# A change to a kernel

A Trainium2 kernel in raw Bass. Each change is traced through the code before it is run; then its result is given, and at the end why.

## The inputs

From the reference program:

~~~python
D_MODEL = 1024
BATCH = 1
SEQ = 2048
DEPTH = 1
DEC_BATCH = 8
DEC_SEQ = 8
PAST_LEN = 16384
PAGE_SIZE = 128
D_MIX = D_MODEL
HEAD_DIM = 64
W_CONV = D_MIX // 4
W_GMLP = D_MIX // 2
W_POOL = D_MIX - W_CONV - W_GMLP
N_GMLP_HEADS = W_GMLP // HEAD_DIM
POOL_WINDOWS = (2, 4, 8, 16)
N_POOL_GROUPS = len(POOL_WINDOWS)
POOL_GROUP_DIM = W_POOL // N_POOL_GROUPS
CONV_WIDTH = 3
CONV_BUF = CONV_WIDTH - 1
POOL_BUF = max(POOL_WINDOWS) - 1
CHUNK = 128
D_FF = 4 * D_MODEL
D_IN_PROJ = 3 * W_CONV + 2 * W_GMLP + W_POOL
DEEPNORM_ALPHA = (2.0 * DEPTH) ** 0.25
DEEPNORM_BETA = (8.0 * DEPTH) ** -0.25
LN_EPS = 1e-5
kernel_name = "hymba_conv_gmlp_pool_deepnorm_adaln_step"
_drawn_inputs = setup_inputs
def setup_inputs(seed: int = 0) -> dict:
    key = jax.random.key(seed)
    ks = jax.random.split(key, 24)
    def nrm(k, shape, scale=1.0):
        return jax.random.normal(k, shape, jnp.float32) * scale
    return {
        "x_prompt": nrm(ks[0], (BATCH, SEQ, D_MODEL)),
        "x_sample": nrm(ks[1], (DEC_BATCH, DEC_SEQ, D_MODEL)),
        "c_prompt": nrm(ks[2], (BATCH, D_MODEL)),
        "c_sample": nrm(ks[3], (DEC_BATCH, D_MODEL)),
        "state_conv": nrm(ks[4], (DEPTH, DEC_BATCH, CONV_BUF, W_CONV)),
        "state_pool": nrm(ks[5], (DEPTH, DEC_BATCH, POOL_BUF, W_POOL)),
        "w_ada": nrm(ks[6], (DEPTH, D_MODEL, 6 * D_MODEL), 0.5 * D_MODEL ** -0.5),
        "b_ada": nrm(ks[7], (DEPTH, 6 * D_MODEL), 0.01),
        "w_in": nrm(ks[8], (DEPTH, D_MODEL, D_IN_PROJ), D_MODEL ** -0.5),
        "conv_w": nrm(ks[9], (DEPTH, CONV_WIDTH, W_CONV), CONV_WIDTH ** -0.5),
        "sgu_g": 1.0 + nrm(ks[10], (DEPTH, W_GMLP), 0.1),
        "sgu_b": nrm(ks[11], (DEPTH, W_GMLP), 0.01),
        "w_s": nrm(ks[12], (DEPTH, N_GMLP_HEADS, CHUNK, CHUNK), CHUNK ** -0.5),
        "b_s": 1.0 + nrm(ks[13], (DEPTH, N_GMLP_HEADS, CHUNK), 0.1),
        "pool_w": nrm(ks[14], (DEPTH, N_POOL_GROUPS, POOL_GROUP_DIM, POOL_GROUP_DIM), POOL_GROUP_DIM ** -0.5),
        "pool_scale": 1.0 + nrm(ks[15], (DEPTH, W_POOL), 0.1),
        "w_out": nrm(ks[16], (DEPTH, D_MIX, D_MODEL), DEEPNORM_BETA * D_MIX ** -0.5),
        "ln1_g": 1.0 + nrm(ks[17], (DEPTH, D_MODEL), 0.1),
        "ln1_b": nrm(ks[18], (DEPTH, D_MODEL), 0.01),
        "w_up": nrm(ks[19], (DEPTH, D_MODEL, D_FF), D_MODEL ** -0.5),
        "w_down": nrm(ks[20], (DEPTH, D_FF, D_MODEL), DEEPNORM_BETA * D_FF ** -0.5),
        "ln2_g": 1.0 + nrm(ks[21], (DEPTH, D_MODEL), 0.1),
        "ln2_b": nrm(ks[22], (DEPTH, D_MODEL), 0.01),
    }
def setup_inputs(seed=0):
    import zlib
    import numpy as np
    out = dict(_drawn_inputs(seed))
    spreads = {}
    factors = {'b_ada': 3.207,
     'sgu_b': 5.525,
     'b_s': 4.395,
     'pool_scale': 8.0,
     'ln1_b': 5.796,
     'ln2_b': 5.699}
    for name, (base, spread) in spreads.items():
        noise = np.random.default_rng([zlib.crc32(name.encode()), seed]).standard_normal(out[name].shape)
        drawn = base * np.exp(spread * noise) if base else spread * noise
        out[name] = __import__('jax').numpy.asarray(drawn.astype(out[name].dtype))
    for name, factor in factors.items():
        out[name] = (out[name] * factor).astype(out[name].dtype)
    return out
~~~

## The kernel

This version passes the check below. Parts that the changes do not touch are left out, as marked.

~~~python
from contextlib import ExitStack
import concourse.bass as bass
from concourse import mybir
F32 = mybir.dt.float32
F32R = mybir.dt.float32r
I32 = mybir.dt.int32
ACT = mybir.ActivationFunctionType
ALU = mybir.AluOpType
P = 128
D = 1024
KD = D // P
SEQ = 2048
GT = 512
SUPERS = SEQ // GT
NB, DT = 8, 8
ST = NB * DT
W_CONV, W_GMLP, W_POOL = 256, 512, 256
FF = 4 * D
HEADS = 8
HALF = D // 2
COL_B, COL_C, COL_X = 0, W_CONV, 2 * W_CONV
COL_U = 3 * W_CONV
COL_V = COL_U + W_GMLP
COL_P = COL_V + W_GMLP
CONV_BUF, POOL_BUF = 2, 15
# ... lines 26 to 30 left out
SLOTS = 4
# ... lines 32 to 37 left out
LAST = ALL_BLOCKS - 1
# ... lines 39 to 59 left out
SLAB = {x: MLP0 + n for n, x in enumerate(MLP_ORDER)}
# ... lines 61 to 90 left out
V_BANK = [4, 5, 6, 7, 3]
# ... lines 92 to 107 left out
TAB_ROWS = [6 * KD, KD, KD, W_GMLP // P, W_POOL // P, 3 * W_CONV // P]
TAB = [sum(TAB_ROWS[0:i]) for i in range(len(TAB_ROWS) + 1)]
# ... lines 110 to 117 left out
def tokens(t):
    return slice(P * t, P * t + rows_of(t))
# ... lines 120 to 171 left out
def decoder_layer_kernel(nc, x_prompt, x_sample, c_prompt, c_sample, state_conv, state_pool,
                         w_ada, b_ada, w_in, conv_w, sgu_g, sgu_b, w_s, b_s, pool_w, pool_scale,
                         w_out, ln1_g, ln1_b, w_up, w_down, ln2_g, ln2_b,
# ... lines 175 to 177 left out
    with ctx:
        ctx.enter_context(nc.allow_non_contiguous_dma(reason="small tables turned by the DMA, once"))
        def sb(name, shape, dt=F32):
            return ctx.enter_context(nc.sbuf_tensor(name, shape, dt))
        def sem(name):
            return ctx.enter_context(nc.semaphore(name))
# ... lines 184 to 197 left out
        v_rows1 = at("mixer", "v_rows1", [P, W_GMLP])
        wsT = at("mixer", "wsT", [P, HEADS, P])
        wsS = at("mixer", "wsS", [P, HEADS, ST])
# ... lines 201 to 220 left out
        w_s_rows = nc.alloc_sbuf_tensor_at("w_s_rows", [P, D], F32, offset=mix0 + 16 * D)
        prep = nc.alloc_sbuf_tensor_at("prep", [P, 2, D], F32, offset=mix0 + 20 * D)
        c_rows = nc.alloc_sbuf_tensor_at("c_rows", [P, D], F32, offset=mix0 + 28 * D)
        xt = sb("xt", [P, 5, D])
        acc = sb("acc", [P, 5, D])
        ident = sb("ident", [P, P])
# ... lines 227 to 229 left out
        gs = sb("gs", [P, D])
        htmp = sb("htmp", [P, 2, GT + ST])
        invw = sb("invw", [P, 2])
        invtab = sb("invtab", [P, 2, 16])
        zcarry = sb("zcarry", [P, 2, CONV_BUF])
        pcarry = sb("pcarry", [P, 2, POOL_BUF])
        zstate = sb("zstate", [P, 2, NB * CONV_BUF])
        pstate = sb("pstate", [P, 2, NB * POOL_BUF])
        st = sb("st", [P, 5, 2, 6])
        sel = sb("sel", [P, 1 + NB])
        tabs = sb("tabs", [P, TAB[-1]])
        biasT, sgu_gT, pscale = (tabs[:, TAB[i]:TAB[i + 1]] for i in (0, 3, 4))
        lnT = tabs[:, TAB[1]:TAB[3]].rearrange("p (i k) -> p i k", i=2)
        convw = tabs[:, TAB[5]:].rearrange("p (w c) -> p c w", c=2)
        ln_now = (sb("mv", [P, 5, 2]), sb("rstd", [P, 5]), sb("rtmp", [P, 5]))
        ln_end = (sb("mv_end", [P, 5, 2]), sb("rstd_end", [P, 5]), sb("rtmp_end", [P, 5]))
        ps = ctx.enter_context(nc.psum_tensor("ps", [P, 8, 512], F32))
# ... lines 247 to 253 left out
        zp_ = scratch(CONV_BUF + GT)
        zs_ = scratch(NB * (CONV_BUF + DT)).rearrange("p (b n) -> p b n", b=NB)
        pp_ = scratch(POOL_BUF + GT)
        psm = scratch(NB * (POOL_BUF + DT)).rearrange("p (b n) -> p b n", b=NB)
        bufA = scratch(GT + ST)
        bufB = scratch(GT + ST)
        zlast = scratch(2 * (CONV_BUF + NB * CONV_BUF)).rearrange("p (c n) -> p c n", c=2)
        plast = scratch(2 * (POOL_BUF + NB * POOL_BUF)).rearrange("p (c n) -> p c n", c=2)
        x0_tile = [acc[:, 4, :], xs[:, 1, :], g1row[:, :], xs[:, 0, :]]
        fold = pstate[:, 0, 0:ST]
        next_rows = [gs[:, :], xt[:, 4, :], rows[:, LN_G, :], rows[:, LN_B, :]]
        mix_buf = [xt[:, 4, :], gs[:, :]]
        sample_sums = pair_sums[:, :, :].rearrange("p k n -> p (k n)")
        sums_of = [lambda i: acc[:, 4, HALF * i:HALF * i + HALF],
                   lambda i: more_sums[:, 0, HALF * i:HALF * i + HALF],
                   lambda i: more_sums[:, 1, HALF * i:HALF * i + HALF],
                   lambda i: acc[:, 2 + i, 0:HALF], lambda i: acc[:, 2 + i, HALF:],
                   lambda i: acc[:, i, HALF:], lambda i: acc[:, i, 0:HALF]]
        STATES = [(o_conv_p[0, 0], CONV_BUF, 0), (o_conv_s[0].rearrange("b r c -> (b r) c"), NB * CONV_BUF, 1),
                  (o_pool_p[0, 0], POOL_BUF, 2), (o_pool_s[0].rearrange("b r c -> (b r) c"), NB * POOL_BUF, 3)]
        s_c = sem("s_c")
        s_pre = sem("s_pre")
        s_tab = sem("s_tab")
        s_tT = sem("s_tT")
        gate_in = sem("gate_in")
        xs_in = sem("xs_in")
        x0_loaded = sem("x0_loaded")
        ada_in = [sem(f"ada_in{i}") for i in range(8)]
        ada_mm = sem("ada_mm")
        ada_row = sem("ada_row")
        ada_tr = sem("ada_tr")
        ada_T = sem("ada_T")
        ada_rows_in = [sem(f"ada_rows_in{i}") for i in range(2)]
        ada_out = [sem(f"ada_out{i}") for i in range(2)]
        s_biasT = sem("s_biasT")
        s_sel = sem("s_sel")
        x0_tr = sem("x0_tr")
        s_mod2 = sem("s_mod2")
        s_corner = sem("s_corner")
        s_fence = sem("s_fence")
        s_cT = sem("s_cT")
        s_ident = sem("s_ident")
        xs_split = sem("xs_split")
        xs_tr = sem("xs_tr")
        s_silu = sem("s_silu")
        s_prepe = sem("s_prepe")
        s_prep = sem("s_prep")
        s_pool0 = sem("s_pool0")
        s_pret = sem("s_pret")
# ... lines 303 to 394 left out
        def ada_part(u):
            return gs[:, ADA_COLS * (u % 2):ADA_COLS * (u % 2) + ADA_COLS]
        def ada_rows(u, n=1 + NB):
            return gs[0:n, ADA_COLS * (2 + u // 2 % 2):ADA_COLS * (2 + u // 2 % 2) + ADA_COLS]
# ... lines 399 to 404 left out
        def v_place(t, nt):
            return v_rows1[0:rows_of(t), :] if t == 4 else v_rows4[:, t, 0:W_GMLP]
# ... lines 407 to 410 left out
        def _(sp):
            def ada_weights(u):
                if u >= 6:
                    sp.wait_ge(ada_mm, 4 * (u - 5 if u < ADA_FIRST else u - 1))
                sp.dma_start(ada_buffer(u), w_ada_v[:, :, ada_col(u):ada_col(u) + ADA_COLS]
                             ).then_inc(ada_in[u % 8], 16)
            def ada_rows_load(u):
                if is_gate(u):
                    if gate_turn(u) == 0:
                        sp.wait_ge(s_ident, 1)
                    if gate_turn(u) >= 2:
                        sp.wait_ge(ada_out[u // 2 % 2], 16 * (gate_turn(u) // 2))
                    sp.dma_start(ada_rows(u), bcast(b_ada[0, ada_col(u):ada_col(u) + ADA_COLS], 1 + NB)
                                 ).then_inc(ada_rows_in[u // 2 % 2], 16)
            def ada_rows_out(u):
                if is_gate(u):
                    sp.wait_ge(ada_T, u + 1)
                    sp.dma_start(mod_rows[:, ada_col(u):ada_col(u) + ADA_COLS], ada_rows(u)
                                 ).then_inc(ada_out[u // 2 % 2], 16)
            def ada_piece(u):
# ... lines 431 to 452 stand in the diff
                for g in range(4):
                    q, c = 64 * (g % 2), g // 2
                    sp.dma_start(prep[q:q + 64, 0, P * c + q:P * c + q + 64], pool_w[0, g]).then_inc(s_corner, 16)
                sp.wait_ge(s_pret, 1)
                for b in range(NB):
                    sp.dma_start(prep[DT * b:DT * b + DT, 0, 2 * P:2 * P + HEADS * ST].rearrange(
                                     "p (h i) -> p h i", h=HEADS)[:, :, DT * b:DT * b + DT],
                                 prep[0:DT, 1, :].rearrange("p (h i) -> p h i", h=HEADS)[:, :, 0:DT]
                                 ).then_inc(s_corner, 16)
            def slab(g, free=True):
                slot = g % RAW
                if free:
                    sp.wait_ge(lo_done, g - RAW + 1)
                if g < MLP0:
                    n = g % MIX_SLABS
                    if n < SLAB_FM:
                        src, k = w_in_v[:, 2 * n:2 * n + 2, COL_V:COL_V + W_GMLP], 2
                    elif n < SLAB_O:
                        col = FM_COLS[n - SLAB_FM]
                        src, k = w_in_v[:, :, col:col + P], KD
                    else:
                        h, pair = (n - SLAB_O) // 4, O_PAIRS[(n - SLAB_O) % 4]
                        src, k = w_out_v[:, pair[0]:pair[0] + 2, HALF * h:HALF * h + HALF], 2
                    dst = raw[:, slot, :].rearrange("p (k n) -> p k n", k=k)
                else:
# ... lines 478 to 480 left out
                    if kind == "U":
                        dst = dst.rearrange("p (k n) -> p k n", k=KD)
                        src = w_up_v[:, :, P * (4 * k + i):P * (4 * k + i) + P]
                    elif kind == "P":
                        src = w_down_v[:, 4 * k + i, :]
                    elif B >= T1:
                        src = w_mix[B - T1, k]
                    else:
                        dst = dst.rearrange("p (q n) -> p q n", q=2)
                        col = HALF if B == B22 else 0
                        src = w_pair_v[:, k, :, 0 if B == B11 else 1, col:col + HALF]
                sp.dma_start(dst, src).then_inc(raw_loaded[slot], 16)
                if g < MLP0:
                    weight_mix(g)
            def mix_view(c):
                b, q, h = c // 4, c // 2 % 2, c % 2
                return b, q, slice(Q * h, Q * h + Q)
            def weight_mix(g):
                for c, (after, buf) in enumerate(MIX_JOBS):
                    turn = [x for _, x in MIX_JOBS[0:c]].count(buf)
                    b, q, cols = mix_view(c)
                    if g == after + 2:
                        sp.wait_ge(mix_made, c + 1)
                        sp.dma_start(w_mix[:, b, :, HALF * q + cols.start:HALF * q + cols.stop].rearrange(
                                         "k p n -> p k n"),
                                     mix_buf[buf].rearrange("p (k n) -> p k n", k=4)).then_inc(mix_stored[buf], 16)
                for c, (after, buf) in enumerate(MIX_JOBS):
                    turn = [x for _, x in MIX_JOBS[0:c]].count(buf)
                    b, q, cols = mix_view(c)
                    if g == after:
# ... lines 511 to 516 left out
                        for i in range(2):
                            sp.dma_start(mix_buf[buf][:, HALF * i:HALF * i + HALF].rearrange("p (d n) -> p d n", d=2),
                                         w_pair_v[:, b, q, i, :].rearrange("p (d n) -> p d n", d=2)[:, :, cols]
                                         ).then_inc(mix_in[buf], 16)
            def stage(e, t):
                if t >= 2 or e > 1:
                    sp.wait_ge(xt_tr, 4 * (e - 1) + t - 1)
                if e < SUPERS:
                    src = x_prompt[0, e * GT + P * t:e * GT + P * t + P, :]
                else:
                    src = n_rows(0, t)
                sp.dma_start(xs[:, t % 2, :], src).then_inc(stage_in[t % 2], 16)
            def load_residual(s):
                for t in range(4):
                    sp.dma_start(xt[:, t, :], x_prompt[0, s * GT + P * t:s * GT + P * t + P, :]
                                 ).then_inc(x_loaded[t], 16)
            def load_gs(which):
                for b in range(NB):
                    sp.dma_start(gs[DT * b:DT * b + DT, :],
                                 bcast(mod_rows[1 + b, which * D:which * D + D], DT)).then_inc(gs_loaded, 16)
            def store_n(s):
                for t in range(tiles_of(s)):
                    if t < 2:
                        sp.wait_ge(xn_act, 2 * s + t + 1)
                    else:
                        sp.wait_ge(xn_dve, 2 * s + t - 1)
                    sp.dma_start(n_rows(s, t), xt[0:rows_of(t), t, :]).then_inc(n_stored, 16)
            def store_y(s, t):
                if s < SUPERS - 1:
                    sp.wait_ge(y_ready, 4 * s + t + 1)
                elif t >= 3:
                    sp.wait_ge(y_pool, t - 2)
                else:
                    sp.wait_ge(y_ready, 4 * s + 3 - t)
                if t < 4:
                    dst = y_prompt[0, s * GT + P * t:s * GT + P * t + P, :]
                else:
# ... lines 554 to 563 stand in the diff
            corners()
            slab(2, free=False)
            ada_weights(6)
            ada_weights(7)
            slab(3)
            sp.dma_start(xt[0:ST, 4, :], x_sample.rearrange("b t d -> (b t) d")).then_inc(xs_in, 16)
            for half in range(2):
                sp.dma_start(gate_tab[64 * half:64 * half + 64, :, :],
                             bcast(b_s[0].rearrange("(q two) i -> two q i", two=2)[half], 64)
                             ).then_inc(gate_in, 16)
            slab(4)
            ada_piece(8)
            slab(5)
            ada_piece(9)
            slab(6)
            sp.wait_ge(x_split, 8)
            sp.dma_start(g1row[:, 0:W_GMLP], bcast(sgu_b[0], P)).then_inc(bias_in, 16)
# ... lines 581 to 604 left out
            for s in range(1, SUPERS):
                for n in range(MIX_SLABS):
# ... lines 607 to 612 left out
                    if n == 7 and s == SUPERS - 1:
# ... lines 614 to 616 left out
                        for i, row in enumerate((sgu_g, sgu_b)):
                            sp.dma_start(xs[0:ST, 1, W_GMLP * i:W_GMLP * i + W_GMLP], bcast(row[0], ST)
                                         ).then_inc(sgu_rows, 16)
                    if n == 15 and s == SUPERS - 1:
                        sp.wait_ge(v_rows, 1)
                        sp.dma_start(o_v_s[0].rearrange("b t c -> (b t) c"), gs[0:ST, 0:W_GMLP]
# ... lines 623 to 653 left out
            for n, (kind, b, i) in enumerate(MLP_ORDER):
# ... lines 655 to 658 left out
                if s == 0:
                    if (r, i) == (1, 2):
                        store_n(SUPERS - 1)
                    if (r, i) == (2, 1):
# ... lines 663 to 665 left out
                        load_ln(ln1_g, ln1_b)
                    if (r, i) == (2, 3):
                        sp.wait_ge(st_rows, 8)
                        for dst, k, q in STATES:
                            sp.dma_start(dst, gs[0:k, 2 * P * q:2 * P * q + 2 * P]).then_inc(st_stored, 16)
                else:
# ... lines 672 to 677 left out
                    if (r, i) == (4, 3):
                        sp.wait_ge(y_ready, 4 * s)
                        load_ln(ln1_g, ln1_b)
# ... lines 681 to 700 left out
        def _(pool):
# ... lines 702 to 707 left out
            step(pool.memset(gs[:, 2 * ADA_COLS:], 0.0))
            step(pool.memset(ident[:, :], 0.0))
            pool.affine_select(out=ident[:, :], in_=ident[:, :], compare_op=ALU.not_equal, fill=1.0,
# ... lines 711 to 716 left out
            for g, w in enumerate(WINDOWS):
# ... lines 718 to 722 left out
            def lo_part(g):
                pool.wait_ge(hi_done, g + 1)
                for half in range(2):
                    cols = slice(HALF * half, HALF * half + HALF)
                    ins = pool.tensor_tensor(W[:, g % SLOTS, 1, cols], raw[:, g % RAW, cols],
                                             W[:, g % SLOTS, 0, cols], ALU.subtract)
# ... lines 729 to 732 left out
            v = prep[0:ST, 0, 2 * P:2 * P + HEADS * ST].rearrange("p (h i) -> p h i", h=HEADS)
            step(pool.affine_select(out=wsS[0:ST, :, :], in_=v, compare_op=ALU.is_ge, fill=0.0,
                                    base=0, pattern=[[0, HEADS], [1, ST]], channel_multiplier=-1))
# ... lines 736 to 738 left out
            v = prep[:, 1, :].rearrange("p (h i) -> p h i", h=HEADS)
            pool.affine_select(out=wsT[:, :, :], in_=v, compare_op=ALU.is_ge, fill=0.0,
                               base=0, pattern=[[0, HEADS], [1, P]], channel_multiplier=-1).then_inc(s_prep, 1)
            def gate_acc(s, t):
                pool.wait_ge(sums_ready, 2 * s + (1 if t >= 2 else 2))
                for half in range(2):
                    cols = slice(HALF * half, HALF * half + HALF)
                    a = acc[:, t, cols]
                    ins = pool.tensor_tensor(a, a, rows[:, G2_ROW, cols], ALU.mult)
# ... lines 748 to 755 left out
            def end_rows(t, n):
# ... lines 757 to 760 left out
                for half in range(2):
                    cols = slice(HALF * half, HALF * half + HALF)
                    pool.tensor_tensor(x[:, cols], x[:, cols], rows[0:rows_of(t), LN_G, cols], ALU.mult
                                       ).then_inc(y_scaled, 1)
                pool.wait_ge(y_scaled, 2 * n)
                for half in range(2):
                    cols = slice(HALF * half, HALF * half + HALF)
                    ins = pool.tensor_tensor(x[:, cols], x[:, cols], rows[0:rows_of(t), LN_B, cols], ALU.add)
                ins.then_inc(y_pool, 1)
            gate_after = {}
            for s in range(SUPERS - 1):
                b = BLOCKS * s + BLOCKS
                gate_after[SLAB["U", b + 1, 0]] = [(s, 3), (s, 2)]
                gate_after[SLAB["U", b + 1, 2]] = [(s, 1), (s, 0)]
            for g in range(2, N_SLABS):
                lo_part(g)
                for c, (after, buf) in enumerate(MIX_JOBS):
                    if g == after - 1:
                        weight_mix(c, buf)
                for s, t in gate_after.get(g, []):
                    if (s, t) == (0, 3):
                        pool.wait_ge(rows_loaded, ln1_loaded(0))
                    gate_acc(s, t)
            for n, t in enumerate((3, 4)):
# ... lines 785 to 790 stand in the diff
            def hi_part(g, free=True):
                if g >= N_SLABS:
                    return
                act.wait_ge(raw_loaded[g % RAW], (g // RAW + 1) * 16)
                if free:
                    act.wait_ge(slab_used, g - SLOTS + 1)
                act.activation(W[:, g % SLOTS, 0, :], raw[:, g % RAW, :], ACT.Copy).then_inc(hi_done, 1)
            def ada_sums(u):
                act.wait_ge(ada_mm, 4 * u + 4)
                act.activation(ada_part(u), ps[:, 1 + 2 * (u % 2), 0:ADA_COLS], ACT.Copy).then_inc(ada_row, 1)
            def ada_turned(u):
                act.wait_ge(ada_tr, u + 1)
                bank = 1 + 2 * (u % 2)
                if is_gate(u):
                    act.activation(ada_rows(u), ps[0:1 + NB, bank, 0:ADA_COLS], ACT.Copy).then_inc(ada_T, 1)
                    return
                if u == 0:
                    act.wait_ge(s_biasT, 1)
# ... lines 809 to 813 left out
            def x0_affine(k):
# ... lines 815 to 818 left out
                act.activation(htmp[:, k % 2, 0:GT], ps[:, 2 * (k % 2), :], ACT.Identity,
                               bias=modT[:, SH1 * KD + k, 0:1], scale=modT[:, SC1 * KD + k, 0:1]
                               ).then_inc(x_tmp, 1)
            def x_affine(e, t):
# ... lines 823 to 825 left out
                for half in range(2):
                    for q in range(4):
                        k = 4 * half + q
                        tile = ps[:, set_banks(e, t)[half], P * q:P * q + P]
# ... lines 830 to 844 left out
            def relu2(b, i, nt):
# ... lines 846 to 853 left out
                x = htmp[:, i % 2, :]
# ... lines 855 to 857 left out
                else:
                    for c, (a0, a1) in enumerate(chunks(nt)):
# ... lines 860 to 870 left out
            def high_sample(f):
                act.activation(sample_hid(f, 0), htmp[:, f % 2, GT:], ACT.Copy).then_inc(sample_hi, 1)
            def high_first(b, i, nt):
                high(b, i // 2, A11, A11 + 1, htmp[:, 0, Q:GT])
                if b == LAST:
                    high(b, i // 2, A21, A21 + 1, htmp[:, 0, 0:Q])
                if nt == 5:
                    high_sample(4 * b + i)
            def high_rest(b, pair, what):
# ... lines 880 to 887 left out
                high(b, pair, A22, A12 + 1, htmp[:, 1, 0:GT])
# ... lines 889 to 973 left out
            for h in range(2):
                act.wait_ge(d_done, PRODUCTS * LAST + 3 + h)
                act.activation(sample_sums[:, HALF * h:HALF * h + HALF], ps[:, 2 + h, :], ACT.Copy
# ... lines 977 to 980 left out
        def _(pe):
# ... lines 982 to 998 left out
            def ada_turn(u):
# ... lines 1000 to 1002 left out
                if is_gate(u):
                    pe.wait_ge(ada_rows_in[u // 2 % 2], 16 * (gate_turn(u) // 2 + 1))
                    o = ps[0:1 + NB, 1 + 2 * (u % 2), 0:ADA_COLS]
                    pe.matmul(o, sel[:, :], ada_part(u), start=True, stop=False)
                    ins = pe.matmul(o, ident[:, 0:1 + NB], ada_rows(u, P), start=False, stop=True)
                else:
                    for q in range(2):
                        ins = pe.matmul(ps[:, 1 + 2 * (u % 2), (1 + NB) * q:(1 + NB) * (q + 1)],
                                        ada_part(u)[:, P * q:P * q + P], sel[:, :], start=True, stop=True)
                ins.then_inc(ada_tr, 1)
            pe.wait_ge(s_c, 32)
            pe.wait_ge(s_ident, 1)
            for k in range(KD):
                ins = pe.transpose(ps[:, 0, (1 + NB) * k:(1 + NB) * (k + 1)],
                                   c_rows[0:1 + NB, P * k:P * k + P], ident[0:1 + NB, 0:1 + NB])
            ins.then_inc(s_cT, 1)
            pe.wait_ge(s_tab, 16 * len(TAB_ROWS))
# ... lines 1020 to 1035 stand in the diff
                if s == 0:
                    pe.wait_ge(x_split, 2 * n + 2)
                order = v_order(nt) if n else range(nt)
                for pos, t in enumerate(order):
                    r = rows_of(t)
                    if n == 0 and s:
                        pe.wait_ge(x_split, 8 * s + 2 * min(t, 3) + 2)
                        pe.wait_ge(o_evac, 8 * (s - 1) + (t + 1 if t < 4 else 8))
                    for kk in range(2):
                        k = 2 * n + kk
                        ins = mm3(ps[0:r, V_BANK[t], :], hA[:, 0, k, tokens(t)], hA[:, 1, k, tokens(t)],
                                  W[:, n, 0, 512 * kk:512 * kk + 512], W[:, n, 1, 512 * kk:512 * kk + 512],
                                  k == 0, k == KD - 1)
                    if n == 3 and pos < nt - 1:
                        ins.then_inc(v_done, 1)
                ins.then_inc(slab_used, 1)
            def x0_transposes(k):
                if k >= 2:
                    pe.wait_ge(x_tmp, k - 1)
                for t in range(4):
                    ins = pe.transpose(ps[:, 2 * (k % 2), P * t:P * t + P],
                                       x0_tile[t][:, P * k:P * k + P], ident[:, :])
                ins.then_inc(x0_tr, 1)
            pe.wait_ge(x0_loaded, 64)
            x0_transposes(0)
            x0_transposes(1)
# ... lines 1062 to 1072 stand in the diff
            pe.wait_ge(xs_in, 16)
            pe.wait_ge(ada_T, ADA_FIRST)
            for k in range(KD):
                ins = pe.transpose(ps[:, 1 + 2 * (k // 4), P * (k % 4):P * (k % 4) + ST],
                                   xt[0:ST, 4, P * k:P * k + P], ident[0:ST, 0:ST])
            ins.then_inc(xs_tr, 1)
            v_slab(0, 3)
            def fm_product(g, x, bank, nt):
                pe.wait_ge(lo_done, g + 1)
                w = W[:, g % SLOTS, :, :].rearrange("p l (k n) -> p l k n", k=KD)
                for c, (a, b) in enumerate(chunks(nt)):
                    for k in range(KD):
                        ins = mm3(ps[:, bank + c, 0:b - a], w[:, 0, k, :], w[:, 1, k, :],
                                  x[:, 0, k, a:b], x[:, 1, k, a:b], k == 0, k == KD - 1)
                ins.then_inc(slab_used, 1)
            def sgu_product(out, v, w, r):
                for pair in range(4):
# ... lines 1090 to 1096 left out
            def x_transposes(e, t):
                src = xs[:, t % 2, :]
# ... lines 1099 to 1107 left out
                for k in range(KD):
                    ins = pe.transpose(ps[:, set_banks(e, t)[k // 4], P * (k % 4):P * (k % 4) + P],
                                       src[:, P * k:P * k + P], ident[:, :])
                ins.then_inc(xt_tr, 1)
            def mixer(s):
# ... lines 1113 to 1116 left out
                for stage in mixer_stages(s, False):
# ... lines 1118 to 1135 left out
                    elif stage[0] == "S":
                        for i, t in enumerate(stage[1]):
# ... lines 1138 to 1147 left out
                    else:
# ... lines 1149 to 1152 left out
                        for q, (a, b) in enumerate(chunks(nt)):
# ... lines 1154 to 1156 left out
                def o_product(h, q, t):
                    r = rows_of(t)
                    for kk, k in enumerate(O_PAIRS[q]):
# ... lines 1160 to 1195 left out
            def up(b, i):
# ... lines 1197 to 1202 left out
                for c, (lo, hi) in enumerate(chunks(nt)):
# ... lines 1204 to 1220 left out
            def down_sample(b, j, p, h, f, start):
                w, x = SLAB["K", b, j] % SLOTS, hid_s[:, b % 2, f, :]
                for part in range(2):
                    pe.matmul(ps[:, 2 + h, :], x, W[:, w, part, HALF * p:HALF * p + HALF],
                              start=start and part == 0, stop=False)
            def down(b, j):
# ... lines 1227 to 1230 left out
                for i in range(2):
# ... lines 1232 to 1243 left out
                    for p in range(2):
                        x, cols = hid(b, p), slice(P * i, P * i + P)
                        ins = mm3(ps[:, bank, :], x[:, 0, a, cols], x[:, 1, a, cols],
                                  W[:, g % SLOTS, 0, HALF * p:HALF * p + HALF],
                                  W[:, g % SLOTS, 1, HALF * p:HALF * p + HALF], p == 0, p == 1)
# ... lines 1249 to 1251 left out
            def final():
                for t, h, f in FINAL_STEPS:
                    slot, cols = SLAB["P", LAST, f] % SLOTS, slice(HALF * h, HALF * h + HALF)
                    w_hi, w_lo = W[:, slot, 0, cols], W[:, slot, 1, cols]
# ... lines 1256 to 1262 left out
                    else:
                        j = 2 * (3 - t) + h
                        if f == 0:
                            pe.wait_ge(d_evac, FINAL_SUMS + (j - 3 if j >= 4 else 0))
                            pe.wait_ge(sums_ready, 2 * SUPERS - (1 if t >= 2 else 0))
                            pe.matmul(ps[:, 4 + j % 4, :], ident[:, :], acc[:, t, cols], start=True, stop=False)
                        x, q = hid(LAST, f // 2), slice(P * (t % 2), P * (t % 2) + P)
# ... lines 1270 to 1273 left out
                    if (t, h, f) == (2, 0, 3):
# ... lines 1275 to 1277 left out
                        for c in range(2):
                            pe.matmul(ps[0:ST, c, :], fold, sample_sums[:, HALF * c:HALF * c + HALF],
                                      start=True, stop=True).then_inc(folded, 1)
            def n_transposes(s, k):
# ... lines 1282 to 1286 left out
                for t in range(4):
                    ins = pe.transpose(ps[:, 2 + k % 2, P * t:P * t + P], next_rows[t][:, P * k:P * k + P],
                                       ident[:, :])
                ins.then_inc(n_tr, 1)
            def sample_transposes():
                pe.wait_ge(xn_dve, 2 * SUPERS + 1)
                pe.wait_ge(st_rows, 8)
                for k in range(KD):
                    ins = pe.transpose(ps[:, 2, ST * k:ST * k + ST], xt[0:ST, 4, P * k:P * k + P],
                                       ident[0:ST, 0:ST])
                ins.then_inc(h2s_tr, 1)
            def state_transposes():
                for c in range(2):
                    for q, a in enumerate((zlast[:, c, 0:CONV_BUF], zlast[:, c, CONV_BUF:],
                                           plast[:, c, 0:POOL_BUF], plast[:, c, POOL_BUF:])):
                        ins = pe.transpose(ps[0:a.shape[1], 2 + c, P * q:P * q + P], a, ident[:, :])
# ... lines 1303 to 1317 left out
        def _(dve):
# ... lines 1319 to 1330 left out
            def tables_turned():
                dve.wait_ge(s_ident, 1)
                do(dve.tensor_tensor(sel[:, :], ident[:, 0:1 + NB], ident[:, 32:33 + NB], ALU.add))
                do(dve.tensor_tensor(sel[:, :], sel[:, :], ident[:, 64:65 + NB], ALU.add))
                dve.tensor_tensor(sel[:, :], sel[:, :], ident[:, 96:97 + NB], ALU.add).then_inc(s_sel, 1)
                dve.wait_ge(s_tT, 1)
                do(dve.tensor_copy(tabs[:, :], ps[:, 4, 0:TAB[-1]]))
# ... lines 1338 to 1377 left out
            def modulate_sample(o, src, mul, add):
                do(dve.tensor_tensor(o, src, mul, ALU.mult))
                do(dve.tensor_tensor(o, o, add, ALU.add))
            def x0_sample():
                dve.wait_ge(xs_tr, 1)
                x = acc[:, 0, 0:KD * ST].rearrange("p (k b t) -> p k b t", k=KD, b=NB)
                for half in range(2):
                    ks = slice(4 * half, 4 * half + 4)
                    src = ps[:, 1 + 2 * half, :].rearrange("p (k n) -> p k n", k=4)[:, :, 0:ST]
                    mul, add = (modT[:, q * KD + 4 * half:q * KD + 4 * half + 4, 1:].unsqueeze(3)
                                .to_broadcast([P, 4, NB, DT]) for q in (SC1, SH1))
                    modulate_sample(x[:, ks], src.rearrange("p k (b t) -> p k b t", b=NB), mul, add)
                x = acc[:, 0, 0:KD * ST].rearrange("p (k n) -> p k n", k=KD)
                signal(split(hA[:, 0, :, GT:GT + ST], hA[:, 1, :, GT:GT + ST], x), xs_split, 1)
            def h2_sample():
                dve.wait_ge(h2s_tr, 1)
                for half in range(2):
                    x = ps[:, 2, 256 * half:256 * half + 256].rearrange("p (k b t) -> p k b t", k=4, b=NB)
                    mul, add = (m[:, 4 * half:4 * half + 4, 1:].unsqueeze(3).to_broadcast([P, 4, NB, DT])
# ... lines 1397 to 1405 left out
            def x0_feature(k):
                dve.wait_ge(x_tmp, k + 1)
                signal(split(hA[:, 0, k, 0:GT], hA[:, 1, k, 0:GT], htmp[:, k % 2, 0:GT]), x_split, k + 1)
            def x_tile(e, t):
                for half in range(2):
                    n = 8 * e + 2 * t + half + 1
                    dve.wait_ge(x_tmp, n)
                    ks = slice(4 * half, 4 * half + 4)
                    x = ps[:, set_banks(e, t)[half], :].rearrange("p (k n) -> p k n", k=4)
                    signal(split(hA[:, 0, ks, tokens(t)], hA[:, 1, ks, tokens(t)], x), x_split, n)
            def v_sample(s):
                dve.wait_ge(v_norm, 4 * s + 1)
                dve.wait_ge(sgu_rows, 32)
                o = gs[0:ST, 0:W_GMLP]
                do(dve.tensor_tensor(o, v_rows1[0:ST, :], xs[0:ST, 1, 0:W_GMLP], ALU.mult))
                signal(dve.tensor_tensor(o, o, xs[0:ST, 1, W_GMLP:], ALU.add), v_rows, 1)
            def sgu_tile(s, t, count):
                dve.wait_ge(sgu_done, 8 * s + 2 * count)
                r = rows_of(t)
                for pair in range(4):
                    src, dst = ps[:, V_BANK[t], r * pair:r * pair + r], sg[:, pair, tokens(t)]
                    table = gate_tab[:, pair, 0:r]
                    if t == 4:
                        src = src.rearrange("p (b i) -> p b i", b=NB)
                        dst = dst.rearrange("p (b i) -> p b i", b=NB)
                        table = gate_tab[:, pair, 0:DT].unsqueeze(1).to_broadcast([P, NB, DT])
                    ins = dve.scalar_tensor_tensor(dst, src, sgu_gT[:, pair:pair + 1], table, ALU.mult, ALU.add)
# ... lines 1433 to 1440 left out
            def copy_pieces(s, f, nt, bank, prompt, sample, other=None):
                ps_ = pieces(bank, nt)
                for n, (src, a) in enumerate(ps_):
                    w = src.shape[1]
# ... lines 1445 to 1447 left out
                    else:
                        src = src.rearrange("p (b i) -> p b i", b=NB)
                        dst = sample
                        o = None if other is None else other[:, GT:GT + ST].rearrange("p (b i) -> p b i", b=NB)
                    ins = dve.tensor_copy(dst, src) if o is None else dve.tensor_tensor(dst, src, o, ALU.mult)
# ... lines 1453 to 1461 left out
            def conv_fm(s, nt, f, bank):
                part, c = FM_PARTS[f]
                wait_fm(s, f)
                if part == "c":
                    dve.tensor_copy(as_fm(htmp[:, 0, :], nt), fm_view(bank, nt)).then_inc(fm_evac, 1)
                    dve.wait_ge(fm_evac, s * N_FM + f + 1)
                elif part == "x":
                    do(dve.tensor_copy(zp_[:, 0:CONV_BUF], zcarry[:, c, :]))
                    if nt == 5:
                        do(dve.tensor_copy(zs_[:, :, 0:CONV_BUF],
                                           zstate[:, c, :].rearrange("p (b n) -> p b n", b=NB)))
                    copy_pieces(s, f, nt, bank, zp_[:, CONV_BUF:], zs_[:, :, CONV_BUF:], htmp[:, 0, :])
# ... lines 1474 to 1483 left out
                    step(dve.tensor_copy(zcarry[:, c, :], zp_[:, GT:GT + CONV_BUF]))
                    if nt == 5:
                        step(dve.tensor_copy(zlast[:, c, 0:CONV_BUF], zp_[:, GT:GT + CONV_BUF]))
                        step(dve.tensor_copy(
                            zlast[:, c, CONV_BUF:].rearrange("p (b n) -> p b n", b=NB), zs_[:, :, DT:]))
# ... lines 1489 to 1494 left out
            def pool_fm(s, nt, f, bank):
                c = FM_PARTS[f][1]
                wait_fm(s, f)
                do(dve.tensor_copy(pp_[:, 0:POOL_BUF], pcarry[:, c, :]))
                if nt == 5:
                    do(dve.tensor_copy(psm[:, :, 0:POOL_BUF],
                                       pstate[:, c, :].rearrange("p (b n) -> p b n", b=NB)))
                copy_pieces(s, f, nt, bank, pp_[:, POOL_BUF:], psm[:, :, POOL_BUF:])
                sync()
                dve.wait_ge(fm_evac, s * N_FM + f + 1)
                seqs = [(pp_, lambda b, lo, hi: b[:, lo:hi], GT, htmp[:, 0, 0:GT], lambda b: b)]
                if nt == 5:
                    seqs.append((psm, lambda b, lo, hi: b[:, :, lo:hi], DT,
                                 htmp[:, 0, GT:GT + ST].rearrange("p (b i) -> p b i", b=NB),
                                 lambda b: b[:, 0:NB * (POOL_BUF + DT)].rearrange("p (b n) -> p b n", b=NB)))
                for z, cut, n, d, shape in seqs:
                    L = POOL_BUF + n
                    A, B = shape(bufA), shape(bufB)
# ... lines 1513 to 1517 left out
                    for q, S in ((slice(0, 64), A), (slice(64, P), B)):
                        step(dve.scalar_tensor_tensor(d[q], cut(S, POOL_BUF, L)[q], invw[q, c:c + 1],
                                                      cut(z, POOL_BUF, L)[q], ALU.mult, ALU.subtract))
                    sync()
                    if n == GT and s == 0:
                        for q, S in ((slice(0, 64), A), (slice(64, P), B)):
                            step(dve.tensor_tensor(d[q, 0:16], S[q, POOL_BUF:POOL_BUF + 16],
                                                   invtab[q, c, :], ALU.mult))
                        sync()
                        do(dve.tensor_tensor(d[:, 0:16], d[:, 0:16], z[:, POOL_BUF:POOL_BUF + 16],
                                             ALU.subtract))
                step(dve.tensor_copy(pcarry[:, c, :], pp_[:, GT:GT + POOL_BUF]))
                if nt == 5:
                    step(dve.tensor_copy(plast[:, c, 0:POOL_BUF], pp_[:, GT:GT + POOL_BUF]))
                    step(dve.tensor_copy(
                        plast[:, c, POOL_BUF:].rearrange("p (b n) -> p b n", b=NB), psm[:, :, DT:]))
                sync()
                n = width(nt)
                signal(split(spl[:, c, 0, 0:n], spl[:, c, 1, 0:n], htmp[:, 0, 0:n]), d_ready, 2 * s + c + 1)
# ... lines 1537 to 1548 left out
            def out_tile(s, nt, h, t):
# ... lines 1550 to 1557 left out
                r, cols = rows_of(t), slice(HALF * h, HALF * h + HALF)
                o = ps[0:r, o_bank(h, t, nt), :]
                do(dve.tensor_tensor(o, o, g1row[:, cols] if t < 4 else gs[0:ST, cols], ALU.mult))
                x = xt[0:r, t, cols]
# ... lines 1562 to 1565 left out
            def mixer(s):
                nt, first = tiles_of(s), s == 0
                for pos, t in enumerate(v_order(nt)):
# ... lines 1569 to 1595 left out
                    else:
                        pool_out(s, nt, stage[1])
                if nt == 4:
                    for t in range(4):
                        x_tile(s + 1, t)
                else:
                    for t in range(3):
                        x_tile(s + 1, t)
                dve.wait_ge(g1_loaded, 16)
                for t in range(nt):
                    out_tile(s, nt, 0, t)
                if nt == 5:
                    x_tile(s + 1, 3)
                for t in range(nt):
                    out_tile(s, nt, 1, t)
                scale_bias(0, nt, ln_end, o_stats, s + 1)
                for t in range(2, nt):
# ... lines 1613 to 1624 stand in the diff
            dve.wait_ge(s_prep, 2)
            for s in range(SUPERS):
                mixer(s)
            def low(b, pair, a, k, x, count):
                n = 6 * b + 3 * pair + count
                dve.wait_ge(hid_hi, n)
                h = hid(b, pair)
                signal(dve.tensor_tensor(flat_part(h, 1, a, k), x, flat_part(h, 0, a, k), ALU.subtract),
                       hid_ready, n)
            def low_sample(f):
                dve.wait_ge(sample_hi, f - 4 * LAST_GROUP + 1)
                do(dve.tensor_tensor(sample_hid(f, 1), htmp[:, f % 2, GT:], sample_hid(f, 0), ALU.subtract))
            def low_first(b, i, nt):
                if nt == 5:
                    low_sample(4 * b + i)
                low(b, i // 2, A11, A11 + 1, htmp[:, 0, Q:GT], 1)
                if b == LAST:
                    low(b, i // 2, A21, A21 + 1, htmp[:, 0, 0:Q], 2)
            def add_pair(b, pair):
                dve.wait_ge(relu_done, 4 * b + 2 * pair + 2)
                (a21, a11), (a22, a12) = ((htmp[:, i, 0:Q], htmp[:, i, Q:GT]) for i in range(2))
# ... lines 1646 to 1648 left out
                if b >= LAST_GROUP:
                    step(dve.tensor_tensor(sum_s[:, :], htmp[:, 0, GT:], htmp[:, 1, GT:], ALU.add))
                do(dve.tensor_tensor(s2, s1, a11, ALU.subtract))
                signal(dve.tensor_tensor(s4, a12, s2, ALU.subtract), s_sums, 2 * b + pair + 1)
            def low_rest(b, pair, what):
# ... lines 1654 to 1662 left out
                low(b, pair, A22, A12 + 1, htmp[:, 1, 0:GT], 3)
# ... lines 1664 to 1674 left out
            def end_sums(t):
                r = rows_of(t)
                for i in range(2):
                    sums(t, i, xt[0:r, t, HALF * i:HALF * i + HALF])
# ... lines 1679 to 1686 left out
            def final(n, t):
                for h in range(2):
                    j, cols = 2 * (3 - t) + h, slice(HALF * h, HALF * h + HALF)
                    dve.wait_ge(d_done, PRODUCTS * LAST + 2 * n + h + 1)
                    o = ps[:, 4 + j % 4, :]
                    do(dve.tensor_tensor(o, o, rows[:, G2_ROW, cols], ALU.mult))
                    x = xt[:, t, cols]
# ... lines 1694 to 1696 left out
            def final_sample():
                dve.wait_ge(gs_loaded, 2 * 16 * NB)
                for h in range(2):
                    dve.wait_ge(folded, h + 1)
                    o, cols = ps[0:ST, h, :], slice(HALF * h, HALF * h + HALF)
                    do(dve.tensor_tensor(o, o, gs[0:ST, cols], ALU.mult))
                    x = xt[0:ST, 4, cols]
# ... lines 1704 to 1706 left out
            def down(b, j):
                for i in range(2):
# ... lines 1709 to 1712 left out
                    a, src = sums_of[j](i), ps[:, product_bank(b, j, i), :]
                    dve.wait_ge(d_evac, sums_done(b - 1, j, i))
                    dve.tensor_tensor(a, a, src, ALU.add).then_inc(d_evac, 1)
            def outputs(s, steps):
# ... lines 1717 to 1719 left out
                m2, m3, m5, m4 = acc[:, 2:4, 0:HALF], acc[:, 2:4, HALF:], acc[:, 0:2, HALF:], acc[:, 0:2, 0:HALF]
# ... lines 1721 to 1743 left out
            def states():
                dve.wait_ge(st_tr, 1)
                for q, (_, n, _) in enumerate(STATES):
                    for c in range(2):
                        dve.tensor_copy(gs[0:n, 2 * P * q + P * c:2 * P * q + P * c + P],
# ... lines 1749 to 1772 left out
            for kind, b, i in MLP_ORDER[0:-5]:
                s, r = divmod(b, BLOCKS)
                if kind == "U":
# ... lines 1776 to 1781 left out
                    if b == LAST and i == 0:
                        signal(dve.tensor_tensor(fold, ident[:, 0:ST], ident[:, ST:], ALU.add), s_fold, 1)
# ... lines 1784 to 1815 left out
_INS = ["x_prompt", "x_sample", "c_prompt", "c_sample", "state_conv", "state_pool", "w_ada", "b_ada",
        "w_in", "conv_w", "sgu_g", "sgu_b", "w_s", "b_s", "pool_w", "pool_scale", "w_out", "ln1_g",
        "ln1_b", "w_up", "w_down", "ln2_g", "ln2_b"]
_OUTS = [(1, SEQ, D), (NB, DT, D), (1, 1, CONV_BUF, W_CONV), (1, 1, POOL_BUF, W_POOL),
         (1, NB, CONV_BUF, W_CONV), (1, NB, POOL_BUF, W_POOL), (1, NB, DT, W_GMLP)]
def kernel(**inputs):
# ... lines 1822 to 1830 left out
    for i, shape in enumerate(_OUTS):
# ... lines 1832 to 1838 left out
~~~

## The check

Each version is built for the chip and then run in the instruction-level simulator with its race detector on. The run must end, and the outputs must be finite and agree with the reference within bounds. A version can fail by a data race, a semaphore race, a deadlock, NaN or inf, wrong values, a read of memory that it has not written, or a refusal by the build. The simulator fills memory that was never written with NaN and refuses most reads of bytes that still belong to an earlier tile.

## Change 1, to the kernel above

~~~diff
--- before.py
+++ after.py
@@ -431,22 +431,18 @@
                 ada_weights(u)
                 ada_rows_out(u - 3)
                 ada_rows_load(u)
-            def x0_load(t):
-                sp.dma_start(x0_tile[t], x_prompt[0, P * t:P * t + P, :]).then_inc(x0_loaded, 16)
-            sp.dma_start(c_rows[0:1, :], c_prompt).then_inc(s_c, 16)
-            sp.dma_start(c_rows[1:1 + NB, :], c_sample).then_inc(s_c, 16)
-            tables = [b_ada[0].rearrange("(q p) -> q p", p=P), ln1_g[0].rearrange("(q p) -> q p", p=P),
-                      ln1_b[0].rearrange("(q p) -> q p", p=P), sgu_g[0].rearrange("(q p) -> q p", p=P),
-                      pool_scale[0].rearrange("(q p) -> q p", p=P),
-                      conv_w[0].rearrange("w (c p) -> (w c) p", p=P)]
-            for i, src in enumerate(tables):
-                sp.dma_start(gs[TAB[i]:TAB[i + 1], 0:P], src).then_inc(s_tab, 16)
+            def x0_load(t, half):
+                cols = slice(HALF * half, HALF * half + HALF)
+                sp.dma_start(x0_tile[t][:, cols], x_prompt[0, P * t:P * t + P, cols]).then_inc(x0_loaded, 16)
             ada_weights(0)
+            for t in range(4):
+                x0_load(t, 0)
+            ada_weights(1)
             sp.dma_start(w_s_rows[:, :].rearrange("p (h j) -> p h j", h=HEADS),
                          w_s[0].rearrange("h i j -> i h j")).then_inc(s_pre, 16)
-            sp.dma_start(htmp[0:NB * CONV_BUF, 0, 0:W_CONV],
+            sp.dma_start(v_rows1[0:NB * CONV_BUF, 0:W_CONV],
                          state_conv[0].rearrange("b r c -> (b r) c")).then_inc(s_pre, 16)
-            sp.dma_start(htmp[0:NB * POOL_BUF, 1, 0:W_POOL],
+            sp.dma_start(v_rows1[0:NB * POOL_BUF, W_CONV:W_CONV + W_POOL],
                          state_pool[0].rearrange("b r c -> (b r) c")).then_inc(s_pre, 16)
             def corners():
                 sp.wait_ge(s_prep, 1)
@@ -554,10 +550,10 @@
                     dst = y_sample.rearrange("b t d -> (b t) d")
                 sp.dma_start(dst, xt[0:rows_of(t), t, :]).then_inc(y_stored[t], 16)
             slab(0, free=False)
+            ada_weights(2)
+            ada_weights(3)
             for t in range(4):
-                x0_load(t)
-            for u in range(1, 4):
-                ada_weights(u)
+                x0_load(t, 1)
             slab(1, free=False)
             ada_weights(4)
             ada_weights(5)
@@ -785,6 +781,14 @@
                 end_rows(t, n + 1)
         @block.scalar
         def _(act):
+            act.dma_start(c_rows[0:1, :], c_prompt).then_inc(s_c, 16)
+            act.dma_start(c_rows[1:1 + NB, :], c_sample).then_inc(s_c, 16)
+            tables = [b_ada[0].rearrange("(q p) -> q p", p=P), ln1_g[0].rearrange("(q p) -> q p", p=P),
+                      ln1_b[0].rearrange("(q p) -> q p", p=P), sgu_g[0].rearrange("(q p) -> q p", p=P),
+                      pool_scale[0].rearrange("(q p) -> q p", p=P),
+                      conv_w[0].rearrange("w (c p) -> (w c) p", p=P)]
+            for i, src in enumerate(tables):
+                act.dma_start(gs[TAB[i]:TAB[i + 1], 0:P], src).then_inc(s_tab, 16)
             act.wait_ge(s_cT, 1)
             act.activation(siluT[:, :, 0:1 + NB], ps[:, 0, 0:KD * (1 + NB)].rearrange("p (k n) -> p k n", k=KD),
                            ACT.Silu).then_inc(s_silu, 1)
@@ -1020,16 +1024,6 @@
             pe.transpose(ps[:, 4, 0:TAB[-1]], gs[0:TAB[-1], 0:P], ident[0:TAB[-1], 0:TAB[-1]]).then_inc(s_tT, 1)
             pe.wait_ge(s_silu, 1)
             ada_product(0)
-            pe.wait_ge(s_pre, 48)
-            for c in range(2):
-                pe.transpose(ps[:, 5, 16 * c:16 * c + 16], htmp[0:16, 0, P * c:P * c + P], ident[0:16, 0:16])
-            for c in range(2):
-                pe.transpose(ps[:, 5, 128 + 120 * c:128 + 120 * c + 120],
-                             htmp[0:120, 1, P * c:P * c + P], ident[0:120, 0:120])
-            for h in range(HEADS):
-                ins = pe.transpose(ps[:, 6 + h // 4, P * (h % 4):P * (h % 4) + P],
-                                   w_s_rows[:, P * h:P * h + P], ident[:, :])
-            ins.then_inc(s_prepe, 1)
             def v_slab(s, n):
                 nt = tiles_of(s)
                 pe.wait_ge(lo_done, MIX_SLABS * s + n + 1)
@@ -1062,11 +1056,25 @@
             ada_product(1)
             ada_turn(0)
             ada_turn(1)
+            pe.wait_ge(s_pre, 48)
+            for c in range(2):
+                pe.transpose(ps[:, 5, 16 * c:16 * c + 16], v_rows1[0:16, P * c:P * c + P], ident[0:16, 0:16])
+            for c in range(2):
+                pe.transpose(ps[:, 5, 128 + 120 * c:128 + 120 * c + 120],
+                             v_rows1[0:120, W_CONV + P * c:W_CONV + P * c + P], ident[0:120, 0:120])
+            for h in range(HEADS):
+                ins = pe.transpose(ps[:, 6 + h // 4, P * (h % 4):P * (h % 4) + P],
+                                   w_s_rows[:, P * h:P * h + P], ident[:, :])
+            ins.then_inc(s_prepe, 1)
             for n in range(3):
                 ada_product(2 * n + 2)
                 ada_product(2 * n + 3)
                 ada_turn(2 * n + 2)
                 ada_turn(2 * n + 3)
+                if n == 0:
+                    pe.wait_ge(s_pret, 1)
+                if n == 1:
+                    pe.wait_ge(x0_loaded, 128)
                 x0_transposes(2 * n + 2)
                 x0_transposes(2 * n + 3)
                 v_slab(0, n)
@@ -1613,12 +1621,14 @@
                     x = xt[0:rows_of(t), t, :]
                     signal(normalise(x, x, t, ln_end), xn_dve, 2 * s + t - 1)
             tables_turned()
+            x0_feature(0)
+            x0_feature(1)
             dve.wait_ge(s_prepe, 1)
             do(dve.tensor_copy(zstate[:, :, :], ps[:, 5, 0:32].rearrange("p (c n) -> p c n", c=2)))
             do(dve.tensor_copy(pstate[:, :, :], ps[:, 5, 128:368].rearrange("p (c n) -> p c n", c=2)))
             dve.wait_ge(s_prep, 1)
             dve.tensor_copy(prep[:, 1, :].rearrange("p (b n) -> p b n", b=2), ps[:, 6:8, :]).then_inc(s_pret, 1)
-            for k in range(KD):
+            for k in range(2, KD):
                 x0_feature(k)
             dve.wait_ge(ada_T, ADA_FIRST)
             x0_sample()
~~~

### Trace

1. The diff, in order:
- SP prologue: the `c_rows` and `tables` DMAs leave. `x0_load(t)` becomes `x0_load(t, half)` over 512 columns, still on `x0_loaded`. Four half-0 loads come after `ada_weights(0)`, then `ada_weights(1)`. The state loads go to `v_rows1` instead of `htmp`.
- SP after `slab(0)`: `ada_weights(2)`, `ada_weights(3)`, then four half-1 loads.
- ACT: the `c_rows` and table DMAs arrive, on `s_c` and `s_tab`.
- PE: the `s_pre` block, banks 5 to 7, moves from before `v_slab` to after `ada_turn(1)`. New waits are `s_pret` 1 at n = 0 and `x0_loaded` 128 at n = 1.
- DVE: `x0_feature(0)` and `(1)` move ahead of `s_prepe`; the loop starts at 2.

2. Moved DMAs on ACT. Each still adds 16: two to `s_c` (32, PE waits 32) and six to `s_tab` (PE waits `16 * len(TAB_ROWS)` = 96). They are plain fp32 copies into SBUF, legal from the ACT queue per the Trainium skill. Could ACT overwrite `gs[.., 0:P]` through `ada_part(0)` before PE reads it? `ada_sums` waits `ada_mm` at 4, and `ada_product(0)` stands after the table transpose on PE. PE was held by `s_tab` 96, so the tables have landed and been read. Pool's memset begins at `gs` column `2 * ADA_COLS`. With the first two column groups assigned to `ada_part`, and the tables in columns 0 to 127, it does not touch them. This closes.

3. State rows. Writes go to `v_rows1[0:16, 0:256]` and `v_rows1[0:120, 256:512]`. Reads go to `v_rows1[0:16, P*c : P*c+P]` for c = 0, 1 (columns 0 to 255) and `v_rows1[0:120, 256+P*c : ...]` (columns 256 to 511). All three DMAs on `s_pre` total 48, the value waited for. Every read byte is written first. `v_rows1` lies in the mixer area; its exact offset and the offset of the ada buffers stand in omitted lines, so an overlap there cannot be judged.

4. PSUM banks. The moved transposes write 5, 6 and 7. `x0_transposes` writes banks 0 and 2; `ada_product` and `ada_turn` use 1 and 3. The next writer of 5 to 7 is `v_slab(0, 0)`, with `V_BANK` 4, 5, 6, 7. Can it overwrite before DVE has read? DVE copies `zstate` and `pstate` from bank 5 under `do`, then copies banks 6 and 7 with `.then_inc(s_pret, 1)`. PE waits `s_pret` 1 at n = 0, ahead of `v_slab(0, 0)`. DVE's read of bank 4 in `tables_turned` is earlier on its queue. The new wait closes this one.

5. Deadlock around the new order. DVE first waits `x_tmp` 1 and 2 in `x0_feature`. Those need `x0_tr` from `x0_transposes(0)`, `(1)`, and the turned ada pieces 0 and 1. PE issues all of these before its wait on `s_pre`. `s_prepe` follows without any need for `x_split`, then DVE reaches `s_pret`. SP's `corners()` waits for `s_prep` 1 and `s_pret` 1; all four half-1 loads and ada pieces 0 to 5 are issued before it. PE's later wait on `x0_loaded` 128 can therefore be met. The exact order of ACT's calls is omitted, but no cycle shows in the printed lines.

6. `x0_tile` columns. k = 0, 1 reads columns 0 to 255; k = 2, 3 at n = 0 reads 256 to 511, all half 0. At n = 1, k = 4, 5 reads 512 to 767, after the wait for 128. At n = 2, k = 6, 7 stands after that wait as well. The column split is right provided the first wait really proves half 0.

7. Does `pe.wait_ge(x0_loaded, 64)` prove half 0? The line is untouched. Earlier it was the full total: four DMAs times 16 = 64. Now eight DMAs carry `.then_inc(x0_loaded, 16)`, total 128. The SP queue between the fourth half-0 load and the first half-1 load holds `ada_weights(1)`, the `w_s_rows` and two state loads, `slab(0, free=False)`, `ada_weights(2)` and `ada_weights(3)`.
Which of these waits? `ada_weights(u)` waits only for u >= 6. `slab` with `free=False` skips `lo_done`. `weight_mix(0)` waits only where a mixing job names slab 0 or 2 before it; `MIX_JOBS` is omitted, yet such a job would concern `w_mix`, not `x0_loaded`, and no printed SP line waits on `x0_loaded`. `corners()` with its waits comes after the half-1 loads.

8. Example values: half-0 tiles 0, 1, 2 have landed (48), tile 3 is still in flight, and one half-1 load finishes: 64. PE proceeds and reads `x0_tile[3][:, 0:256]` before it is written. Does the one SP queue forbid that? The Trainium skill's DMA page says completion is not FIFO per issuing engine, and that a shared count can be filled by early engine completions of a later DMA. The intervening large transfers make it unlikely in time, but nothing orders it.

9. Could another wait cover the gap? PE before this point waits `s_c`, `s_ident`, `s_tab` and `s_silu`, and `ada_product(0)` needs ada piece 0. None is raised by an x0 load. The half-1 loads need no signal from PE, so they are free to be in flight at the wait. Other in-flight streams in the printed code use separate semaphores (`ada_in[u % 8]`, `stage_in[t % 2]`, `x_loaded[t]`) or wait for totals (`s_pre` 48, `s_tab` 96).

10. Weighing. The moves of banks, states and tables close on printed lines, apart from the unseen offset of `v_rows1`. The partial wait of 64 out of 128 on `x0_loaded` stays open and is independent of timing luck for a detector that compares increments with waits. A semaphore race is forecast; the associated unordered read of an `x0_tile` half is the same fault seen from memory, and ranks behind it.

Verdict before the run: it fails with a semaphore race (chance of passing: 9 in 100).

### Result

The version failed with a semaphore race.

~~~text
SemaphoreRace: PE (I-6419) waits for semaphore $106 x0_loaded >= 64, which can be met by SP (I-75) (incremented it to 16), SP (I-76) (incremented it to 32), SP (I-77) (incremented it to 48), SP (I-78) (incremented it to 64) and also by SP (I-86) (incremented it to 80), SP (I-87) (incremented it to 96), SP (I-88) (incremented it to 112), SP (I-89) (incremented it to 128): on hardware the wait may pass after either.
~~~

## Trying a fix

Steps 7 and 8 found it: PE's wait for `x0_loaded` at 64 counts I-75 to I-78, while I-86 to I-89, the half-1 loads, run unordered. A repair must order those after the counted four; an SP wait does so without another semaphore.

~~~diff
--- before.py
+++ after.py
@@ -553,4 +553,5 @@
             ada_weights(2)
             ada_weights(3)
+            sp.wait_ge(x0_loaded, 64)
             for t in range(4):
                 x0_load(t, 1)
~~~

When SP waits, only the four half-0 loads have been issued on `x0_loaded`, so 64 proves all of them, and the later increments are ordered after those PE counts. PE's 128 remains the full total. SP waits only for its own earlier DMAs, so no cycle arises. What remains is a hidden second fault: `v_rows1` may overlap an early buffer, since its offset stands in a left-out line. That risk is the smaller one. Chance of passing: 85 in 100.

The patched version passed the check.

The pass confirms that `sp.wait_ge(x0_loaded, 64)` cures the fault in the simulator; the patched version was not run on a chip. It shows no failure from the placement of `v_rows1`, which the forecast feared. The wait orders more than PE needs: the half-1 loads, and all SP work behind them, are held until half 0 has landed. A second semaphore for half 1 would keep that overlap. The try's sentence that a repair must order the half-1 loads after the counted four is therefore too strict: a second semaphore, or an order after PE's wait, would also remove the race.

## Why change 1 failed

For a wait for at least a count, an increment that the wait did not count is safe when it is ordered after the wait or after the increments that it counted. The failing version had neither order. The Trainium skill's page on DMA bandwidth and descriptors gives the ground: completion is not FIFO per issuing engine. Before the change, PE's wait was for the full total.

The result on a chip could be wrong too, by stale bytes in the transposes, although the half-1 loads are issued behind several large transfers. The failing version was not run on a chip.

The trace in hindsight. The forecast was right, by the real cause. Steps 7 and 8 decided it. Step 7 holds, and so does the conclusion of step 8, but the example in step 8 is wrong for a chip. Each of these 128-partition loads is spread over the same 16 DMA engines, and an engine's increment lands only after that engine's earlier writes, so a whole half-1 load cannot finish while tile 3 is still in flight. The count can reach 64 too early when engines that are ahead add half-1 increments while another engine still lags in half 0. Step 8's remark that the overtaking is "unlikely in time" is a guess that no run tests. Steps 3, 5 and 7 rested partly on left-out lines: the offset of `v_rows1`, the order of ACT's calls, and `MIX_JOBS`. The patched version keeps these parts unchanged, so its pass settles the first two doubts for the simulator. The message settles the third as far as it matters: nothing made the half-1 loads follow the landing of half 0. The unordered read named in step 10 is the same fault, and the patched version lacks it.

To carry over. When a change adds increments to a semaphore, recount every wait on it. A wait below the total is safe where each increment that it does not count is ordered after the wait or after the increments that it counts. Issuing the DMAs from one queue gives neither order.
